# A change to a kernel

A Trainium2 kernel in Tile for eight cores. Each change is traced through the code before it is run; then its result is given, and at the end why.

## The inputs

From the reference program:

~~~python
D_MODEL = 1024
BATCH = 1
SEQ = 2048
DEPTH = 1
N_META = 16
EPS = 1e-6
A_HEADS = 4
A_DK = 128
A_DV = 128
A_CONV = 4
A_CHUNK = 64
A_WK = A_HEADS * A_DK
A_WV = A_HEADS * A_DV
B_HEADS = 4
B_DK = 128
B_DV = 128
B_CHUNK = 16
B_WK = B_HEADS * B_DK
B_WV = B_HEADS * B_DV
PROJ_SPLITS = (A_WK, A_WK, A_WV, A_HEADS, A_HEADS, A_WV, B_WK, B_WK, B_WV, B_WV, D_MODEL, D_MODEL)
PROJ_WIDTH = sum(PROJ_SPLITS)
kernel_name = 'hybrid_gdn_hgrn2_gated_merge'
_first_inputs = setup_float32
_narrow_inputs = setup_float32
~~~

The reference program's inputs, by name, type and shape, before any split over the cores:

~~~text
x: bfloat16 [1, 2048, 1024]
meta_tokens: bfloat16 [16, 1024]
norm_w: bfloat16 [1, 1024]
w_in: bfloat16 [1, 1024, 6152]
conv_w: bfloat16 [1, 4, 1536]
a_log: bfloat16 [1, 4]
dt_bias: bfloat16 [1, 4]
gnorm_a: bfloat16 [1, 128]
gnorm_b: bfloat16 [1, 128]
hgrn_lower_bounds: bfloat16 [1, 512]
w_branch_a: bfloat16 [1, 512, 1024]
w_branch_b: bfloat16 [1, 512, 1024]
w_out: bfloat16 [1, 1024, 1024]
final_norm_w: bfloat16 [1024]
~~~

## The kernel

This version passes the check below.

~~~python
import numpy as np
import ml_dtypes
from concourse import mybir
import concourse.bass as bass
BF = mybir.dt.bfloat16
F32 = mybir.dt.float32
U16 = mybir.dt.uint16
ACT = mybir.ActivationFunctionType
OP = mybir.AluOpType
GROUPS = [list(range(8))]
def input_shard_spec():
    return {}
def _tables():
    p = np.arange(128)
    r, c = p[:, None], p[None, :]
    blk = (r // 32 == c // 32) & (r % 32 < 16) & (c % 32 < 16)
    sel = np.zeros((128, 4))
    for h in range(4):
        sel[32 * h : 32 * h + 16, h] = 1
    cols = [r == c, r <= c, r > c, (r <= c) & blk, (r > c) & blk, np.ones((128, 128)), sel]
    um, lm = [], []
    for s in (2, 4, 8, 16, 32, 64, 128):
        m = (r // s == c // s) & (r % s < s // 2) & (c % s >= s // 2)
        um.append(m)
        lm.append(m.T)
    cat = lambda l: np.concatenate([np.asarray(x, np.float32) for x in l], axis=1).astype(ml_dtypes.bfloat16)
    selm = np.zeros((8, 35, 152), np.float32)
    for q in range(8):
        for m in range(16):
            selm[q, m, 132 + m] = 1
            for h in range(4):
                selm[q, m, 32 * h + m] = 1
        for j in range(3):
            selm[q, 13 + j if q == 0 else 32 + j, 149 + j] = 1
    return cat(cols), cat(um + lm), selm.astype(ml_dtypes.bfloat16)
def kernel(tc, ins, outs):
    nc = tc.nc
    V, S, G, T, SY = nc.vector, nc.scalar, nc.gpsimd, nc.tensor, nc.sync
    cbf, msk, selm = _tables()
    cbf_d = nc.inline_tensor(cbf, name="ctab")
    msk_d = nc.inline_tensor(msk, name="mtab")
    selm_d = nc.inline_tensor(selm, name="selm")
    x_d = ins["x"][0]
    out_d = outs[0][0]
    def bc(ap, shape):
        return ap.to_broadcast(shape)
    with (
        tc.sbuf_pool(name="per", bufs=1) as per,
        tc.sbuf_pool(name="wp", bufs=6) as wp,
        tc.sbuf_pool(name="tp", bufs=2) as tp,
        tc.psum_pool(name="pp", bufs=3) as pp,
        tc.psum_pool(name="sp", bufs=4) as sp,
        tc.psum_pool(name="mp", bufs=1) as mp,
    ):
        cnt = [0, "ld"]
        def stage(n):
            cnt[1] = n
        NB = {"h2": 3, "f4": 2, "h1": 3, "f2": 4, "tmp4": 2, "sf": 2, "st": 2, "lf": 2}
        def T_(shape, dt=BF, pool=per, tag=None):
            cnt[0] += 1
            n = f"{cnt[1]}_{cnt[0]}"
            if tag in NB:
                return pool.tile(shape, dt, name=n, tag=tag, bufs=NB[tag])
            if tag:
                return pool.tile(shape, dt, name=n, tag=tag)
            return pool.tile(shape, dt, name=n)
        def big():
            return T_([128, 512], F32, sp, "sc")
        ph = {"set": None, "bar": None, "cur": []}
        NOSYNC = mybir.DependencyInfo(mybir.DependencyClass.NoSync, mybir.DependencyReason.DATA)
        LE, SG, SI = "natural_log_exp_and_others", "sigmoid_and_others", "silu_and_others"
        def act(st, *args, **kw):
            if ph["set"] != st:
                bar = S.preload_act_table_set(st)
                for i in ph["cur"]:
                    tc.add_manual_dep(bar.ins, i.ins.name, NOSYNC, reason="table set")
                ph.update(set=st, bar=bar, cur=[])
            i = S.activation(*args, **kw)
            tc.add_manual_dep(i.ins, ph["bar"].ins.name, NOSYNC, reason="table set")
            ph["cur"].append(i)
            return i
        AUX = T_([35, 1024], BF, per, "A8")
        V.memset(AUX[:], 0.0)
        X = T_([128, 2, 1024])
        pid = nc.scalar.partition_id()
        for a in range(2):
            S.dma_start(out=X[:, a, :], in_=x_d[bass.ds(pid * 256 + 128 * a, 128), :])
        S.dma_start(out=AUX[32:35, :], in_=x_d[bass.ds(((pid + 7) & 7) * 256 + 253, 3), :])
        SELM = T_([35, 152])
        S.dma_start(out=SELM[:], in_=selm_d[bass.ds(pid, 1), :, :].rearrange("o r c -> (o r) c"))
        SY.dma_start(out=AUX[0:16, :], in_=ins["meta_tokens"][:, :])
        C = T_([128, cbf.shape[1]])
        SY.dma_start(out=C[:], in_=cbf_d[:, :])
        SV = T_([58, 128])
        SY.dma_start(out=SV[48:56, :], in_=ins["norm_w"][0].rearrange("(j p) -> j p", p=128))
        SY.dma_start(out=SV[0:48, :], in_=ins["conv_w"][0].rearrange("t (j p) -> (t j) p", p=128))
        G.dma_start(out=SV[56:57, :], in_=ins["gnorm_a"][:, :])
        G.dma_start(out=SV[57:58, :], in_=ins["gnorm_b"][:, :])
        WAB = T_([128, 8, 8])
        wv = ins["w_in"][0].rearrange("(k p) c -> p k c", p=128)
        G.dma_start(out=WAB[:], in_=wv[:, :, 1536:1544])
        ALDT = T_([128, 2, 4])
        G.dma_start(out=ALDT[:, 0, :], in_=ins["a_log"][0].partition_broadcast(128))
        G.dma_start(out=ALDT[:, 1, :], in_=ins["dt_bias"][0].partition_broadcast(128))
        def wload(c0):
            w = T_([128, 8, 512], BF, wp, "w")
            SY.dma_start(out=w[:], in_=wv[:, :, c0 : c0 + 512])
            return w
        Wk = wload(512)
        Wf = wload(2568)
        MK = T_([128, msk.shape[1]])
        SY.dma_start(out=MK[:], in_=msk_d[:, :])
        Wv = wload(1024)
        Wq = wload(0)
        Wbq = wload(2056)
        Wi = wload(3080)
        Wz = wload(1544)
        Wg = wload(3592)
        Wga = [wload(4104), wload(4616)]
        Wgb = [wload(5128), wload(5640)]
        def bload(name):
            w = T_([128, 4, 1024], BF, wp, "w")
            SY.dma_start(out=w[:], in_=ins[name][0].rearrange("(k p) c -> p k c", p=128))
            return w
        WBA, WBB = bload("w_branch_a"), bload("w_branch_b")
        WO = []
        for n in range(2):
            w = T_([128, 8, 512], BF, wp, "w")
            SY.dma_start(out=w[:], in_=ins["w_out"][0].rearrange("(k p) c -> p k c", p=128)[:, :, 512 * n : 512 * n + 512])
            WO.append(w)
        FNW = T_([128, 1024])
        G.dma_start(out=FNW[:], in_=ins["final_norm_w"][:].partition_broadcast(128))
        IDN, MLE, MGT, MLEB, MGTB, ONES = (C[:, 128 * i : 128 * i + 128] for i in range(6))
        SEL = C[:, 768:772]
        UM = [MK[:, 128 * i : 128 * i + 128] for i in range(7)]
        LM = [MK[:, 896 + 128 * i : 1024 + 128 * i] for i in range(7)]
        CV = T_([128, 4], F32)
        V.memset(CV[:, 0:1], 1e-6)
        V.memset(CV[:, 1:2], 128e-12)
        V.memset(CV[:, 2:3], 128e-6)
        V.memset(CV[:, 3:4], 1.0)
        SELF = T_([128, 4], F32)
        G.tensor_copy(SELF[:], SEL)
        EPS, EPSA, EPSB, ONE1 = (CV[:, i : i + 1] for i in range(4))
        stage("norm")
        SS = T_([128, 3], F32)
        V.memset(SS[:], 0.0)
        junk = T_([128, 1024], BF, tp, "h2")
        act(LE, junk[:], X[:, 0, :], ACT.Square, accum_out=SS[:, 0:1])
        junk2 = T_([128, 1024], BF, tp, "h2")
        V.scalar_tensor_tensor(junk2[:], X[:, 1, :], 1.0, X[:, 1, :], OP.mult, OP.mult, accum_out=SS[:, 1:2])
        junk3 = T_([128, 1024], BF, tp, "h2")
        act(LE, junk3[0:35, :], AUX[:, :], ACT.Square, accum_out=SS[0:35, 2:3])
        RL = T_([128, 3], F32)
        act(LE, RL[:], SS[:], ACT.Ln, bias=EPS, scale=1.0 / 1024)
        RS = T_([128, 3], F32)
        act(LE, RS[:], RL[:], ACT.Exp, scale=-0.5)
        DG = T_([128, 2, 128])
        for a in range(2):
            V.tensor_scalar(DG[:, a, :], IDN, RS[:, a : a + 1], None, OP.mult)
        SELS = T_([35, 152])
        V.tensor_scalar(SELS[:], SELM[:], RS[0:35, 2:3], None, OP.mult)
        pv = T_([128, 1024], BF, sp, "sc")
        T.transpose(pv[:, 0:58], SV[:, :], IDN[0:58, 0:58])
        SVT = T_([128, 58], F32)
        V.tensor_copy(SVT[:], pv[:, 0:58])
        CW = lambda t, j: SVT[:, 12 * t + j : 12 * t + j + 1]
        NW = lambda k: SVT[:, 48 + k : 49 + k]
        GNA, GNB = SVT[:, 56:57], SVT[:, 57:58]
        XA = T_([128, 8, 408])
        for k in range(8):
            pa = T_([128, 512], F32, sp, "sc")
            T.matmul(pa[:, 0:152], lhsT=AUX[:, 128 * k : 128 * k + 128], rhs=SELS[:, :], start=True, stop=True)
            for a in range(2):
                T.matmul(pa[:, 152 + 128 * a : 280 + 128 * a], lhsT=X[:, a, 128 * k : 128 * k + 128], rhs=DG[:, a, :], start=True, stop=True)
            if k % 2:
                S.activation(XA[:, k, :], pa[:, 0:408], ACT.Copy, scale=NW(k))
            else:
                V.tensor_scalar(XA[:, k, :], pa[:, 0:408], NW(k), None, OP.mult)
        XM = XA[:, :, 0:128]
        XT = XA[:, :, 128:408]
        def projT(w, c, off=24):
            n = 280 - off
            ps = T_([128, 512], F32, pp, "pp")
            for k in range(8):
                T.matmul(ps[:, 0:n], lhsT=w[:, k, 128 * c : 128 * c + 128], rhs=XT[:, k, off:280], start=k == 0, stop=k == 7)
            return ps
        stage("ab")
        pab = T_([128, 512], F32, mp, "mp")
        for i in range(3):
            for k in range(8):
                lt = XM[:, k, :] if i == 2 else XT[:, k, 24 + 128 * i : 152 + 128 * i]
                T.matmul(pab[:, 8 * i : 8 * i + 8], lhsT=lt, rhs=WAB[:, k, :], start=k == 0, stop=k == 7)
        pab3 = pab[:, 0:24].rearrange("p (i c) -> p i c", i=3)
        Y = T_([128, 3, 8], F32)
        V.tensor_scalar(Y[:, :, 0:4], pab3[:, :, 0:4], -1.0, None, OP.mult)
        V.tensor_tensor(Y[:, :, 4:8], pab3[:, :, 4:8], bc(ALDT[:, 1, :].unsqueeze(1), [128, 3, 4]), OP.add)
        YA = T_([128, 3, 8], F32)
        V.scalar_tensor_tensor(YA[:], Y[:], -1.0, Y[:], OP.mult, OP.max)
        act(LE, YA[:], YA[:], ACT.Exp, scale=-1.0)
        act(LE, YA[:], YA[:], ACT.Ln, bias=ONE1)
        SPL = T_([128, 3, 8], F32)
        V.scalar_tensor_tensor(SPL[:], Y[:], 0.0, YA[:], OP.max, OP.add)
        EA = T_([128, 4], F32)
        act(LE, EA[:], ALDT[:, 0, :], ACT.Exp)
        BE = T_([128, 3, 4], F32)
        act(LE, BE[:], SPL[:, :, 0:4], ACT.Exp, scale=-1.0)
        GG = T_([128, 3, 4], F32)
        V.scalar_tensor_tensor(GG[:], SPL[:, :, 4:8], -1.0, bc(EA[:].unsqueeze(1), [128, 3, 4]), OP.mult, OP.mult)
        g9 = T_([128, 9], F32)
        b9 = T_([128, 9], F32)
        for dst, src in ((g9, GG), (b9, BE)):
            V.tensor_copy(dst[:, 0:8].rearrange("p (h a) -> p a h", a=2), src[:, 0:2, :])
            tmp = T_([128, 4], F32, tp, "tmp4")
            V.tensor_tensor(tmp[:], src[:, 2, :], SEL, OP.mult)
            V.reduce_sum(dst[:, 8:9], tmp[:], axis=mybir.AxisListType.X)
        ghi = T_([128, 9])
        V.tensor_copy(ghi[:], g9[:])
        glo = T_([128, 9])
        V.tensor_tensor(glo[:], g9[:], ghi[:], OP.subtract)
        GL = T_([128, 2, 9, 128], BF, per, "A2")
        for i, gs in enumerate((ghi, glo)):
            for ch in range(9):
                (V if i == 0 and ch % 2 else G).tensor_scalar(GL[:, i, ch, :], MLEB if ch == 8 else MLE, gs[:, ch : ch + 1], None, OP.mult)
        stage("convk")
        SQ = {n: T_([128, 4, 276], BF, per, "SQ" + n) for n in "qkv"}
        def conv_proj(n, w, base):
            for h in range(4):
                ps = projT(w, h, 0)
                j = base + h
                acc = T_([128, 512], F32, tp, "f2")[:, 0:276]
                S.activation(acc, ps[:, 4:280], ACT.Copy, scale=CW(3, j))
                for t in (2, 1, 0):
                    V.scalar_tensor_tensor(acc, ps[:, 1 + t : 277 + t], CW(t, j), acc, OP.mult, OP.add)
                act(SI, SQ[n][:, h, :], acc, ACT.Silu)
        conv_proj("k", Wk, 4)
        KM = T_([128, 4, 32])
        V.memset(KM[:], 0.0)
        V.tensor_copy(KM[:, :, 0:16], SQ["k"][:, :, 0:16])
        stage("knorm")
        KR = SQ["k"][:, :, 20:276]
        K2 = T_([128, 4, 256], BF, per, "A3")
        for h in range(4):
            (V if h == 3 else G).tensor_tensor(K2[:, h, :], KR[:, h, :], KR[:, h, :], OP.mult)
        KM2 = T_([128, 128])
        KMf = KM[:].rearrange("p h t -> p (h t)")
        G.tensor_tensor(KM2[:], KMf, KMf, OP.mult)
        pn = T_([128, 512], F32, mp, "mp")
        for ch in range(8):
            h, a = divmod(ch, 2)
            T.matmul(pn[:, ch : ch + 1], lhsT=K2[:, h, 128 * a : 128 * a + 128], rhs=ONES[:, 0:1], start=True, stop=True)
        T.matmul(pn[:, 8:9], lhsT=KM2[:], rhs=ONES[:, 0:1], start=True, stop=True)
        LNK = T_([128, 9], F32)
        act(LE, LNK[:], pn[:, 0:9], ACT.Ln, bias=EPS)
        RN = T_([128, 9], F32)
        act(LE, RN[:], LNK[:], ACT.Exp, scale=-0.5)
        IRN = T_([128, 9], F32)
        act(LE, IRN[:], LNK[:], ACT.Exp, scale=0.5)
        RNB = T_([128, 9], F32)
        V.tensor_tensor(RNB[:], RN[:], b9[:], OP.mult)
        CC = T_([128, 9], F32)
        V.tensor_tensor(CC[:], RNB[:], RN[:], OP.mult)
        CCN = T_([128, 9], F32)
        V.tensor_scalar(CCN[:], CC[:], -1.0, None, OP.mult)
        def KTc(ch):
            if ch == 8:
                return KMf
            h, a = divmod(ch, 2)
            return SQ["k"][:, h, 20 + 128 * a : 148 + 128 * a]
        def QTc(ch):
            h, a = divmod(ch, 2)
            return SQ["q"][:, h, 20 + 128 * a : 148 + 128 * a]
        stage("decay")
        DT = T_([128, 9, 128], BF, per, "A4")
        EGB = T_([128, 8, 128], BF, per, "A5")
        for q in range(3):
            n = 1 if q == 2 else 4
            ps = big()
            for i in range(2):
                T.matmul(ps[:, 0 : 128 * n], lhsT=MGTB if q == 2 else MGT, rhs=GL[:, i, 4 * q : 4 * q + n, :].rearrange("p c i -> p (c i)"), start=i == 0, stop=i == 1)
            act(LE, DT[:, 4 * q : 4 * q + n, :].rearrange("p c i -> p (c i)"), ps[:, 0 : 128 * n], ACT.Exp)
        for q in range(2):
            ps = big()
            for i in range(2):
                T.matmul(ps[:], lhsT=ONES, rhs=GL[:, i, 4 * q : 4 * q + 4, :].rearrange("p c i -> p (c i)"), start=i == 0, stop=i == 1)
            act(LE, EGB[:, 4 * q : 4 * q + 4, :].rearrange("p c i -> p (c i)"), ps[:], ACT.Exp)
        pst = T_([128, 512], F32, mp, "mp")
        for ci, (m, mb) in enumerate(((MLE, MLEB), (MGT, MGTB), (ONES, None))):
            for i, gs in enumerate((ghi, glo)):
                T.matmul(pst[:, 9 * ci : 9 * ci + 8], lhsT=m, rhs=gs[:, 0:8], start=i == 0, stop=i == 1)
            if mb is not None:
                for i, gs in enumerate((ghi, glo)):
                    T.matmul(pst[:, 9 * ci + 8 : 9 * ci + 9], lhsT=mb, rhs=gs[:, 8:9], start=i == 0, stop=i == 1)
        EC = T_([128, 26], F32)
        act(LE, EC[:], pst[:, 0:26], ACT.Exp)
        EGLE, EGGT, EGT = EC[:, 0:9], EC[:, 9:18], EC[:, 18:26]
        DTC = T_([128, 9, 128])
        G.tensor_tensor(DTC[:], DT[:], bc(MLE.unsqueeze(1), [128, 9, 128]), OP.mult)
        KGT = T_([128, 9], F32)
        V.tensor_tensor(KGT[:], RN[:], EGGT, OP.mult)
        stage("Bf")
        FS = T_([128, 4, 276], F32, per, "A6")
        KA = T_([128, 4, 276])
        for h in range(4):
            ps = projT(Wf, h, 0)
            act(SG, FS[:, h, :], ps[:, 4:280], ACT.Sigmoid)
            act(SG, KA[:, h, :], ps[:, 4:280], ACT.Sigmoid, scale=-1.0)
        stage("Bq")
        QB = T_([128, 4, 256])
        for h in range(4):
            ps = projT(Wbq, h)
            act(SI, QB[:, h, :], ps[:, 0:256], ACT.Silu)
        stage("U")
        U = T_([128, 9, 128])
        L = T_([128, 9, 128])
        X0 = T_([128, 9, 128])
        X1 = T_([128, 9, 128])
        for t in (X0, X1):
            G.tensor_copy(t[:], bc(IDN.unsqueeze(1), [128, 9, 128]))
        NG = [4, 4, 1]
        for q in range(3):
            n = NG[q]
            ps = big()
            for i in range(n):
                ch = 4 * q + i
                T.matmul(ps[:, 128 * i : 128 * i + 128], lhsT=KTc(ch), rhs=KTc(ch), start=True, stop=True)
                V.scalar_tensor_tensor(U[:, ch, :], ps[:, 128 * i : 128 * i + 128], CCN[:, ch : ch + 1], DT[:, ch, :], OP.mult, OP.mult)
            pl = T_([128, 1024], BF, sp, "sc")
            for i in range(n):
                T.transpose(pl[:, 128 * i : 128 * i + 128], U[:, 4 * q + i, :], IDN)
            S.copy(L[:, 4 * q : 4 * q + n, :].rearrange("p c i -> p (c i)"), pl[:, 0 : 128 * n])
        stage("inv")
        def um(m, n):
            return bc(m.bitcast(U16).unsqueeze(1), [128, n, 128])
        for q in range(3):
            n = NG[q]
            sl = slice(4 * q, 4 * q + n)
            V.copy_predicated(X0[:, sl, :], um(UM[0], n), U[:, sl, :])
            V.copy_predicated(X1[:, sl, :], um(LM[0], n), L[:, sl, :])
        for lv in range(1, 7):
            for q in range(3):
                if q == 2 and lv > 3:
                    continue
                n = NG[q]
                sl = slice(4 * q, 4 * q + n)
                ps = big()
                for i in range(n):
                    T.matmul(ps[:, 128 * i : 128 * i + 128], lhsT=L[:, 4 * q + i, :], rhs=X0[:, 4 * q + i, :], start=True, stop=True)
                ys = T_([128, n, 128], BF, tp, f"ys{q}")
                S.copy(ys[:].rearrange("p c i -> p (c i)"), ps[:, 0 : 128 * n])
                pz = big()
                for i in range(n):
                    T.matmul(pz[:, 128 * i : 128 * i + 128], lhsT=X1[:, 4 * q + i, :], rhs=ys[:, i, :], start=True, stop=True)
                if lv < 6:
                    pzt = big()
                    for i in range(n):
                        T.matmul(pzt[:, 128 * i : 128 * i + 128], lhsT=ys[:, i, :], rhs=X1[:, 4 * q + i, :], start=True, stop=True)
                V.copy_predicated(X0[:, sl, :], um(UM[lv], n), pz[:, 0 : 128 * n].rearrange("p (c i) -> p c i", c=n))
                if lv < 6:
                    V.copy_predicated(X1[:, sl, :], um(LM[lv], n), pzt[:, 0 : 128 * n].rearrange("p (c i) -> p c i", c=n))
        stage("ktok")
        VK = T_([128, 9, 256])
        AK = T_([128, 9, 256])
        pk = T_([128, 1024], BF, sp, "sc")
        for ch in range(8):
            T.transpose(pk[:, 128 * ch : 128 * ch + 128], KTc(ch), IDN)
        pk3 = pk[:].rearrange("p (c i) -> p c i", c=8)
        V.tensor_tensor(VK[:, 0:8, 128:256], pk3, bc(EGLE[:, 0:8].unsqueeze(2), [128, 8, 128]), OP.mult)
        V.tensor_tensor(AK[:, 0:8, 128:256], pk3, bc(KGT[:, 0:8].unsqueeze(2), [128, 8, 128]), OP.mult)
        pk = T_([128, 1024], BF, sp, "sc")
        T.transpose(pk[:, 0:128], KMf, IDN)
        V.tensor_scalar(VK[:, 8, 128:256], pk[:, 0:128], EGLE[:, 8:9], None, OP.mult)
        V.tensor_scalar(AK[:, 8, 128:256], pk[:, 0:128], KGT[:, 8:9], None, OP.mult)
        stage("Bsc")
        def real(t):
            return t[:, :, 20:276]
        QK = T_([128, 4, 256], BF, per, "A7")
        G.tensor_tensor(QK[:], QB[:], real(KA), OP.mult)
        pd = T_([128, 512], F32, mp, "mp")
        for ch in range(8):
            h, a = divmod(ch, 2)
            T.matmul(pd[:, ch : ch + 1], lhsT=QK[:, h, 128 * a : 128 * a + 128], rhs=ONES[:, 0:1], start=True, stop=True)
        PD = T_([128, 8], F32)
        V.tensor_copy(PD[:], pd[:, 0:8])
        SCT = T_([128, 8, 128])
        for ch in range(8):
            G.tensor_scalar(SCT[:, ch, :], IDN, PD[:, ch : ch + 1], None, OP.mult)
        QC = QB
        V.tensor_tensor(QC[:], QB[:], real(FS), OP.mult)
        FB = real(FS)
        FM = FS[:, :, 0:16]
        for lv in range(7):
            hh = 1 << lv
            nb = 256 // (2 * hh)
            for q in range(2):
                ps = big()
                for i in range(4):
                    ch = 4 * q + i
                    h, a = divmod(ch, 2)
                    T.matmul(ps[:, 128 * i : 128 * i + 128], lhsT=KA[:, h, 20 + 128 * a : 148 + 128 * a], rhs=QC[:, h, 128 * a : 128 * a + 128], start=True, stop=True)
                V.copy_predicated(SCT[:, 4 * q : 4 * q + 4, :], um(UM[lv], 4), ps[:].rearrange("p (c i) -> p c i", c=4))
            k4 = real(KA).rearrange("p h (b s) -> p h b s", s=2 * hh)
            q4 = QC[:].rearrange("p h (b s) -> p h b s", s=2 * hh)
            f4 = FB.rearrange("p h (b s) -> p h b s", s=2)
            for h in range(4):
                G.tensor_tensor(k4[:, h, :, 0:hh], k4[:, h, :, 0:hh], bc(f4[:, h, :, 1:2], [128, nb, hh]), OP.mult)
                V.tensor_tensor(q4[:, h, :, hh : 2 * hh], q4[:, h, :, hh : 2 * hh], bc(f4[:, h, :, 0:1], [128, nb, hh]), OP.mult)
            fn = T_([128, 4, nb], F32)
            V.tensor_tensor(fn[:], f4[:, :, :, 0], f4[:, :, :, 1], OP.mult)
            FB = fn[:]
            if lv < 4:
                m4 = KA[:, :, 0:16].rearrange("p h (b s) -> p h b s", s=2 * hh)
                g4 = FM.rearrange("p h (b s) -> p h b s", s=2)
                for h in range(4):
                    G.tensor_tensor(m4[:, h, :, 0:hh], m4[:, h, :, 0:hh], bc(g4[:, h, :, 1:2], [128, 8 // hh, hh]), OP.mult)
                if lv < 3:
                    gn = T_([128, 4, 8 // hh], F32)
                    G.tensor_tensor(gn[:], g4[:, :, :, 0], g4[:, :, :, 1], OP.mult)
                    FM = gn[:]
        DC = FB.rearrange("p h a -> p (h a)")
        KBM = T_([128, 4, 32])
        G.memset(KBM[:], 0.0)
        G.tensor_copy(KBM[:, :, 0:16], KA[:, :, 0:16])
        stage("convv")
        conv_proj("v", Wv, 8)
        stage("vtok")
        VM = T_([128, 4, 32])
        V.memset(VM[:], 0.0)
        G.tensor_copy(VM[:, :, 0:16], SQ["v"][:, :, 0:16])
        pk = T_([128, 1024], BF, sp, "sc")
        for ch in range(8):
            h, a = divmod(ch, 2)
            T.transpose(pk[:, 128 * ch : 128 * ch + 128], SQ["v"][:, h, 20 + 128 * a : 148 + 128 * a], IDN)
        pk3 = pk[:].rearrange("p (c i) -> p c i", c=8)
        V.tensor_tensor(VK[:, 0:8, 0:128], pk3, bc(IRN[:, 0:8].unsqueeze(2), [128, 8, 128]), OP.mult)
        pk = T_([128, 1024], BF, sp, "sc")
        T.transpose(pk[:, 0:128], VM[:].rearrange("p h t -> p (h t)"), IDN)
        V.tensor_scalar(VK[:, 8, 0:128], pk[:, 0:128], IRN[:, 8:9], None, OP.mult)
        stage("convq")
        conv_proj("q", Wq, 0)
        stage("qe")
        QE = T_([128, 8, 256], BF, per, "A7")
        G.tensor_tensor(QE[:, :, 0:128].rearrange("p (h a) i -> p h a i", a=2), SQ["q"][:, :, 20:276].rearrange("p h (a i) -> p h a i", a=2), EGB[:].rearrange("p (h a) i -> p h a i", a=2), OP.mult)
        for ch in range(8):
            G.tensor_scalar(QE[:, ch, 128:256], IDN, EGT[:, ch : ch + 1], None, OP.mult)
        Q2 = T_([128, 4, 256])
        S.activation(Q2[:], SQ["q"][:, :, 20:276], ACT.Square, scale=float(np.sqrt(128e-6)))
        stage("uw")
        UW = T_([128, 9, 256], BF, per, "A1")
        for c0 in (8, 0, 2, 4, 6):
            n = 1 if c0 == 8 else 2
            ps = big()
            for i in range(n):
                ch = c0 + i
                T.matmul(ps[:, 256 * i : 256 * i + 256], lhsT=X0[:, ch, :], rhs=VK[:, ch, :], start=True, stop=True)
            V.tensor_tensor(UW[:, c0 : c0 + n, :], ps[:, 0 : 256 * n].rearrange("p (c i) -> p c i", c=n), bc(RNB[:, c0 : c0 + n].unsqueeze(2), [128, n, 256]), OP.mult)
        stage("scA")
        for q in range(2):
            ps = big()
            for i in range(4):
                ch = 4 * q + i
                T.matmul(ps[:, 128 * i : 128 * i + 128], lhsT=KTc(ch), rhs=QTc(ch), start=True, stop=True)
                V.scalar_tensor_tensor(AK[:, ch, 0:128], ps[:, 128 * i : 128 * i + 128], RN[:, ch : ch + 1], DTC[:, ch, :], OP.mult, OP.mult)
        stage("PM")
        PM = T_([128, 8, 256], BF, per, "A2")
        for c0 in range(0, 8, 2):
            ps = big()
            for i in range(2):
                T.matmul(ps[:, 256 * i : 256 * i + 256], lhsT=UW[:, c0 + i, 128:256], rhs=AK[:, c0 + i, :], start=True, stop=True)
            V.tensor_tensor(PM[:, c0 : c0 + 2, :].rearrange("p c i -> p (c i)"), QE[:, c0 : c0 + 2, :].rearrange("p c i -> p (c i)"), ps[:], OP.subtract)
        stage("BM")
        BA = T_([128, 8, 128], BF, per, "A3")
        M1 = T_([128, 4, 128])
        for h in range(4):
            ps = big()
            for a in range(2):
                ch = 2 * h + a
                n = 256 if a == 0 else 128
                T.matmul(ps[:, 256 * a : 256 * a + n], lhsT=AK[:, ch, 128:256], rhs=UW[:, ch, 0:n], start=True, stop=True)
            S.copy(BA[:, 2 * h : 2 * h + 2, :], ps[:].rearrange("p (a x) -> p a x", a=2)[:, :, 0:128])
            V.tensor_tensor(M1[:, h, :], QE[:, 2 * h, 128:256], ps[:, 128:256], OP.subtract)
        PAY = T_([128, 8, 384])
        ps = big()
        for h in range(4):
            km = T_([128, 128], BF, tp, "km")
            G.tensor_scalar(km[:], AK[:, 8, 128:256], SELF[:, h : h + 1], None, OP.mult)
            T.matmul(ps[:, 128 * h : 128 * h + 128], lhsT=km[:], rhs=UW[:, 8, 0:128], start=True, stop=True)
        S.copy(PAY[:, 0:4, 256:384], ps[:].rearrange("p (h x) -> p h x", h=4))
        ps = big()
        for h in range(4):
            T.matmul(ps[:, 128 * h : 128 * h + 128], lhsT=M1[:, h, :], rhs=PM[:, 2 * h + 1, 128:256], start=True, stop=True)
        S.copy(PAY[:, 0:4, 0:128], ps[:].rearrange("p (h x) -> p h x", h=4))
        ps = big()
        for h in range(4):
            T.matmul(ps[:, 128 * h : 128 * h + 128], lhsT=PM[:, 2 * h + 1, 128:256], rhs=BA[:, 2 * h, :], start=True, stop=True)
        V.tensor_tensor(PAY[:, 0:4, 128:256], BA[:].rearrange("p (h a) x -> p h a x", a=2)[:, :, 1, :], ps[:].rearrange("p (h x) -> p h x", h=4), OP.add)
        stage("Bv")
        VB = T_([128, 2, 512])
        for a in range(2):
            ps = T_([128, 512], F32, pp, "pp")
            for k in range(8):
                T.matmul(ps[:], lhsT=XT[:, k, 24 + 128 * a : 152 + 128 * a], rhs=Wi[:, k, :], start=k == 0, stop=k == 7)
            S.copy(VB[:, a, :], ps[:])
        VBM = T_([128, 512])
        ps = T_([128, 512], F32, pp, "pp")
        for k in range(8):
            T.matmul(ps[:], lhsT=XM[:, k, :], rhs=Wi[:, k, :], start=k == 0, stop=k == 7)
        S.copy(VBM[:], ps[:])
        stage("Bst")
        KTB = T_([128, 9, 128], BF, per, "A8")
        pk = T_([128, 1024], BF, sp, "sc")
        for ch in range(8):
            h, a = divmod(ch, 2)
            T.transpose(pk[:, 128 * ch : 128 * ch + 128], KA[:, h, 20 + 128 * a : 148 + 128 * a], IDN)
        S.copy(KTB[:, 0:8, :].rearrange("p c i -> p (c i)"), pk[:])
        pk = T_([128, 1024], BF, sp, "sc")
        T.transpose(pk[:, 0:128], KBM[:].rearrange("p h t -> p (h t)"), IDN)
        S.copy(KTB[:, 8, :], pk[:, 0:128])
        BB = T_([128, 8, 128])
        for q in range(2):
            ps = big()
            for i in range(4):
                ch = 4 * q + i
                h, a = divmod(ch, 2)
                T.matmul(ps[:, 128 * i : 128 * i + 128], lhsT=KTB[:, ch, :], rhs=VB[:, a, 128 * h : 128 * h + 128], start=True, stop=True)
            S.copy(BB[:, 4 * q : 4 * q + 4, :].rearrange("p c i -> p (c i)"), ps[:])
        ps = big()
        for h in range(4):
            km = T_([128, 128], BF, tp, "km")
            G.tensor_scalar(km[:], KTB[:, 8, :], SELF[:, h : h + 1], None, OP.mult)
            T.matmul(ps[:, 128 * h : 128 * h + 128], lhsT=km[:], rhs=VBM[:, 128 * h : 128 * h + 128], start=True, stop=True)
        S.copy(PAY[:, 4:8, 256:384], ps[:].rearrange("p (h x) -> p h x", h=4))
        DS = T_([128, 4], F32)
        dc2 = DC.rearrange("p (h a) -> p h a", a=2)
        V.tensor_tensor(DS[:], dc2[:, :, 0], dc2[:, :, 1], OP.mult)
        for h in range(4):
            V.tensor_scalar(PAY[:, 4 + h, 0:128], IDN, DS[:, h : h + 1], None, OP.mult)
            V.scalar_tensor_tensor(PAY[:, 4 + h, 128:256], BB[:, 2 * h, :], DC[:, 2 * h + 1 : 2 * h + 2], BB[:, 2 * h + 1, :], OP.mult, OP.add)
        stage("xch")
        RCV = T_([128, 8, 384], BF, per, "A6")
        with tc.collective(replica_groups=GROUPS, shared_outs=[RCV[:]], sems=1) as cc:
            (recv,) = cc.sems
            inc = cc.remote_dma_broadcast_einops(RCV[:], PAY[:], remote_sem=recv, rearrange="R p S f -> S p R f")
            cc.wait_inc(recv, inc, acquire=[RCV[:]])
        CH = T_([128, 8, 128], BF, per, "SQv")
        V.tensor_copy(CH[:, 0, :], RCV[:, 0, 256:384])
        for c in range(7):
            ps = T_([128, 512], F32, mp, "mp")
            T.matmul(ps[:, 0:128], lhsT=RCV[:, c, 0:128], rhs=CH[:, c, :], start=True, stop=True)
            V.tensor_tensor(CH[:, c + 1, :], RCV[:, c, 128:256], ps[:, 0:128], OP.add)
        SIN = T_([128, 8, 128], BF, per, "A5")
        with tc.collective(replica_groups=GROUPS, shared_outs=[SIN[:]], sems=1) as cc:
            (recv,) = cc.sems
            inc = cc.remote_dma_broadcast_einops(SIN[:], CH[:], remote_sem=recv, rearrange="R p S f -> S p R f")
            cc.wait_inc(recv, inc, acquire=[SIN[:]])
        stage("gate")
        ZG = T_([128, 8, 256])
        for i, w in enumerate((Wz, Wg)):
            for h in range(4):
                ps = projT(w, h)
                act(SI, ZG[:, 4 * i + h, :], ps[:, 0:256], ACT.Silu)
        GT = T_([128, 16, 256])
        for i, w in enumerate(Wga + Wgb):
            for h in range(4):
                ps = projT(w, h)
                act(SI, GT[:, 4 * i + h, :], ps[:, 0:256], ACT.Tanh, scale=0.5)
        stage("s1")
        S1 = T_([128, 8, 128], BF, per, "A4")
        ps = big()
        for h in range(4):
            T.matmul(ps[:, 128 * h : 128 * h + 128], lhsT=PM[:, 2 * h, 128:256], rhs=SIN[:, h, :], start=True, stop=True)
        V.tensor_tensor(S1[:, 0:4, :], BA[:].rearrange("p (h a) x -> p h a x", a=2)[:, :, 0, :], ps[:].rearrange("p (h x) -> p h x", h=4), OP.add)
        for h in range(4):
            V.scalar_tensor_tensor(S1[:, 4 + h, :], SIN[:, 4 + h, :], DC[:, 2 * h : 2 * h + 1], BB[:, 2 * h, :], OP.mult, OP.add)
        OINV = T_([128, 128])
        V.memset(OINV[:], 1.0 / 128)
        MIX = T_([128, 8, 256], BF, per, "A6")
        OB = T_([128, 2, 1024], BF, per, "A7")
        for a in range(2):
            stage("o")
            YT = T_([128, 8, 128], BF, tp, "h2")
            for br in range(2):
                ps = big()
                for h in range(4):
                    st = (SIN if a == 0 else S1)[:, 4 * br + h, :]
                    ch = 2 * h + a
                    o = ps[:, 128 * h : 128 * h + 128]
                    if br == 0:
                        T.matmul(o, lhsT=UW[:, ch, 0:128], rhs=AK[:, ch, 0:128], start=True, stop=False)
                        T.matmul(o, lhsT=st, rhs=PM[:, ch, 0:128], start=False, stop=True)
                    else:
                        T.matmul(o, lhsT=VB[:, a, 128 * h : 128 * h + 128], rhs=SCT[:, ch, :], start=True, stop=False)
                        T.matmul(o, lhsT=st, rhs=QC[:, h, 128 * a : 128 * a + 128], start=False, stop=True)
                o2 = T_([128, 512], BF, tp, "h1")
                S.activation(o2[:], ps[:], ACT.Square)
                pq = big()
                T.matmul(pq[:], lhsT=OINV[:], rhs=o2[:], start=True, stop=br == 1)
                if br == 0:
                    T.matmul(pq[:], lhsT=ONES, rhs=Q2[:, :, 128 * a : 128 * a + 128], start=False, stop=True)
                rr = T_([128, 512], F32, tp, "f2")
                act(LE, rr[:], pq[:], ACT.Ln, bias=EPSA if br == 0 else EPSB)
                act(LE, rr[:], rr[:], ACT.Exp, scale=-0.5)
                zr = T_([128, 4, 128], F32, tp, "f2")
                V.tensor_tensor(zr[:], rr[:].rearrange("p (h t) -> p h t", h=4), ZG[:, 4 * br : 4 * br + 4, 128 * a : 128 * a + 128], OP.mult)
                V.scalar_tensor_tensor(YT[:, 4 * br : 4 * br + 4, :].rearrange("p h t -> p (h t)"), ps[:], (GNA, GNB)[br], zr[:].rearrange("p h t -> p (h t)"), OP.mult, OP.mult)
            stage("br")
            for g in range(2):
                pa, pb = big(), big()
                for br, (pz, w) in enumerate(((pa, WBA), (pb, WBB))):
                    for i in range(4):
                        d = 4 * g + i
                        for h in range(4):
                            T.matmul(pz[:, 128 * i : 128 * i + 128], lhsT=w[:, h, 128 * d : 128 * d + 128], rhs=YT[:, 4 * br + h, :], start=h == 0, stop=h == 3)
                ta = T_([128, 4, 128], BF, tp, "h1")
                V.scalar_tensor_tensor(ta[:], GT[:, 4 * g : 4 * g + 4, 128 * a : 128 * a + 128], 1.0, pa[:].rearrange("p (d t) -> p d t", d=4), OP.add, OP.mult)
                tb = T_([128, 4, 128], BF, tp, "h1")
                V.scalar_tensor_tensor(tb[:], GT[:, 8 + 4 * g : 12 + 4 * g, 128 * a : 128 * a + 128], 1.0, pb[:].rearrange("p (d t) -> p d t", d=4), OP.add, OP.mult)
                V.tensor_tensor(MIX[:, 4 * g : 4 * g + 4, 128 * a : 128 * a + 128], ta[:], tb[:], OP.add)
            stage("wo")
            HR = T_([128, 1088], F32, tp, "f4")[:, 0:1024]
            sf = T_([128, 2], F32, tp, "sf")
            for n in range(2):
                ps = T_([128, 512], F32, pp, "pp")
                for k in range(8):
                    T.matmul(ps[:], lhsT=MIX[:, k, 128 * a : 128 * a + 128], rhs=WO[n][:, k, :], start=k == 0, stop=k == 7)
                V.scalar_tensor_tensor(HR[:, 512 * n : 512 * n + 512], ps[:], 0.5, X[:, a, 512 * n : 512 * n + 512], OP.mult, OP.add)
                jk = T_([128, 1024], BF, tp, "h2")
                S.activation(jk[:, 0:512], HR[:, 512 * n : 512 * n + 512], ACT.Square, accum_out=sf[:, n : n + 1])
            st_ = T_([128, 1], F32, tp, "st")
            V.tensor_tensor(st_[:], sf[:, 0:1], sf[:, 1:2], OP.add)
            act(LE, st_[:], st_[:], ACT.Ln, bias=EPS, scale=1.0 / 1024)
            act(LE, st_[:], st_[:], ACT.Exp, scale=-0.5)
            V.scalar_tensor_tensor(OB[:, a, :], HR, st_[:], FNW[:], OP.mult, OP.mult)
            stage("out")
            for n in range(2):
                EV = T_([128, 8, 512], BF, wp, "w")
                with tc.collective(replica_groups=GROUPS, shared_outs=[EV[:]], sems=1) as cc:
                    (recv,) = cc.sems
                    inc = cc.remote_dma_broadcast_einops(EV[:], OB[:, a, 512 * n : 512 * n + 512], remote_sem=recv, repeat="R p f -> S p R f")
                    cc.wait_inc(recv, inc, acquire=[EV[:]])
                SY.dma_start(out=out_d.rearrange("(r a p) f -> a p r f", r=8, a=2)[a][:, :, 512 * n : 512 * n + 512], in_=EV[:])
~~~

## The check

Each version is built for the chip and then run in the instruction-level simulator with its race detector on. The run must end, and the outputs must be finite and agree with the reference within bounds. A version can fail by a data race, a semaphore race, a deadlock, NaN or inf, wrong values, a read of memory that it has not written, or a refusal by the build. The simulator fills memory that was never written with NaN and refuses most reads of bytes that still belong to an earlier tile. Tile gives a tile its slot at its first write; tiles of one tag take their slots in the order in which the code first writes them, while other ready work may be reordered; a deadlock over slots is found when the kernel is built.

## Change 1, to the kernel above

~~~diff
--- before.py
+++ after.py
@@ -83,9 +83,9 @@
         V.memset(AUX[:], 0.0)
         X = T_([128, 2, 1024])
         pid = nc.scalar.partition_id()
+        S.dma_start(out=AUX[32:35, :], in_=x_d[bass.ds(((pid + 7) & 7) * 256 + 253, 3), :])
         for a in range(2):
             S.dma_start(out=X[:, a, :], in_=x_d[bass.ds(pid * 256 + 128 * a, 128), :])
-        S.dma_start(out=AUX[32:35, :], in_=x_d[bass.ds(((pid + 7) & 7) * 256 + 253, 3), :])
         SELM = T_([35, 152])
         S.dma_start(out=SELM[:], in_=selm_d[bass.ds(pid, 1), :, :].rearrange("o r c -> (o r) c"))
         SY.dma_start(out=AUX[0:16, :], in_=ins["meta_tokens"][:, :])
@@ -221,9 +221,19 @@
         GL = T_([128, 2, 9, 128], BF, per, "A2")
         for i, gs in enumerate((ghi, glo)):
             for ch in range(9):
-                (V if i == 0 and ch % 2 else G).tensor_scalar(GL[:, i, ch, :], MLEB if ch == 8 else MLE, gs[:, ch : ch + 1], None, OP.mult)
+                V.tensor_scalar(GL[:, i, ch, :], MLEB if ch == 8 else MLE, gs[:, ch : ch + 1], None, OP.mult)
         stage("convk")
         SQ = {n: T_([128, 4, 276], BF, per, "SQ" + n) for n in "qkv"}
+        DCW = T_([128, 2, 4, 4, 128])
+        def conv_pe(n, w, base, i):
+            for h in range(4):
+                ps = projT(w, h, 0)
+                pb = T_([128, 280], BF, tp, "pb")
+                S.copy(pb[:], ps[:, 0:280])
+                pc = T_([128, 512], F32, pp, "pp")
+                for t in range(4):
+                    T.matmul(pc[:, 0:276], lhsT=DCW[:, i, h, t, :], rhs=pb[:, 1 + t : 277 + t], start=t == 0, stop=t == 3)
+                act(SI, SQ[n][:, h, :], pc[:, 0:276], ACT.Silu)
         def conv_proj(n, w, base):
             for h in range(4):
                 ps = projT(w, h, 0)
@@ -234,6 +244,10 @@
                     V.scalar_tensor_tensor(acc, ps[:, 1 + t : 277 + t], CW(t, j), acc, OP.mult, OP.add)
                 act(SI, SQ[n][:, h, :], acc, ACT.Silu)
         conv_proj("k", Wk, 4)
+        for i, base in enumerate((8, 0)):
+            for h in range(4):
+                for t in range(4):
+                    G.tensor_scalar(DCW[:, i, h, t, :], IDN, CW(t, base + h), None, OP.mult)
         KM = T_([128, 4, 32])
         V.memset(KM[:], 0.0)
         V.tensor_copy(KM[:, :, 0:16], SQ["k"][:, :, 0:16])
@@ -241,10 +255,10 @@
         KR = SQ["k"][:, :, 20:276]
         K2 = T_([128, 4, 256], BF, per, "A3")
         for h in range(4):
-            (V if h == 3 else G).tensor_tensor(K2[:, h, :], KR[:, h, :], KR[:, h, :], OP.mult)
+            V.tensor_tensor(K2[:, h, :], KR[:, h, :], KR[:, h, :], OP.mult)
         KM2 = T_([128, 128])
         KMf = KM[:].rearrange("p h t -> p (h t)")
-        G.tensor_tensor(KM2[:], KMf, KMf, OP.mult)
+        V.tensor_tensor(KM2[:], KMf, KMf, OP.mult)
         pn = T_([128, 512], F32, mp, "mp")
         for ch in range(8):
             h, a = divmod(ch, 2)
@@ -332,32 +346,50 @@
         stage("inv")
         def um(m, n):
             return bc(m.bitcast(U16).unsqueeze(1), [128, n, 128])
-        for q in range(3):
-            n = NG[q]
-            sl = slice(4 * q, 4 * q + n)
-            V.copy_predicated(X0[:, sl, :], um(UM[0], n), U[:, sl, :])
-            V.copy_predicated(X1[:, sl, :], um(LM[0], n), L[:, sl, :])
-        for lv in range(1, 7):
-            for q in range(3):
-                if q == 2 and lv > 3:
-                    continue
-                n = NG[q]
-                sl = slice(4 * q, 4 * q + n)
+        def half(t, hh, second):
+            v = t.rearrange("p c (b s) -> p c b s", s=2 * hh)
+            return v[:, :, :, hh : 2 * hh] if second else v[:, :, :, 0:hh]
+        def halfm(m, n, hh, second):
+            v = m.bitcast(U16).rearrange("p (b s) -> p b s", s=2 * hh)
+            v = v[:, :, hh : 2 * hh] if second else v[:, :, 0:hh]
+            return bc(v.unsqueeze(1), [128, n, 64 // hh, hh])
+        def ph4(ps, n, hh):
+            return ps[:, 0 : 64 * n].rearrange("p (c b s) -> p c b s", c=n, s=hh)
+        YS = T_([128, 9, 128])
+        G.memset(YS[:], 0.0)
+        GR = [(0, 4), (4, 5)]
+        for c0, n in GR:
+            sl = slice(c0, c0 + n)
+            V.copy_predicated(half(X0[:, sl, :], 1, True), halfm(UM[0], n, 1, True), half(U[:, sl, :], 1, True))
+            V.copy_predicated(half(X1[:, sl, :], 1, False), halfm(LM[0], n, 1, False), half(L[:, sl, :], 1, False))
+        for lv in range(1, 6):
+            hh = 1 << lv
+            for c0, n in GR:
+                if lv > 3:
+                    n = 4
+                sl = slice(c0, c0 + n)
                 ps = big()
                 for i in range(n):
-                    T.matmul(ps[:, 128 * i : 128 * i + 128], lhsT=L[:, 4 * q + i, :], rhs=X0[:, 4 * q + i, :], start=True, stop=True)
-                ys = T_([128, n, 128], BF, tp, f"ys{q}")
-                S.copy(ys[:].rearrange("p c i -> p (c i)"), ps[:, 0 : 128 * n])
+                    T.matmul(ps[:, 64 * i : 64 * i + 64], lhsT=L[:, c0 + i, :], rhs=half(X0[:, c0 + i : c0 + i + 1, :], hh, True), start=True, stop=True)
+                S.copy(half(YS[:, sl, :], hh, True), ph4(ps, n, hh))
                 pz = big()
                 for i in range(n):
-                    T.matmul(pz[:, 128 * i : 128 * i + 128], lhsT=X1[:, 4 * q + i, :], rhs=ys[:, i, :], start=True, stop=True)
-                if lv < 6:
-                    pzt = big()
-                    for i in range(n):
-                        T.matmul(pzt[:, 128 * i : 128 * i + 128], lhsT=ys[:, i, :], rhs=X1[:, 4 * q + i, :], start=True, stop=True)
-                V.copy_predicated(X0[:, sl, :], um(UM[lv], n), pz[:, 0 : 128 * n].rearrange("p (c i) -> p c i", c=n))
-                if lv < 6:
-                    V.copy_predicated(X1[:, sl, :], um(LM[lv], n), pzt[:, 0 : 128 * n].rearrange("p (c i) -> p c i", c=n))
+                    T.matmul(pz[:, 64 * i : 64 * i + 64], lhsT=X1[:, c0 + i, :], rhs=half(YS[:, c0 + i : c0 + i + 1, :], hh, True), start=True, stop=True)
+                pzt = big()
+                for i in range(n):
+                    T.matmul(pzt[:, 64 * i : 64 * i + 64], lhsT=YS[:, c0 + i, :], rhs=half(X1[:, c0 + i : c0 + i + 1, :], hh, False), start=True, stop=True)
+                V.copy_predicated(half(X0[:, sl, :], hh, True), halfm(UM[lv], n, hh, True), ph4(pz, n, hh))
+                V.copy_predicated(half(X1[:, sl, :], hh, False), halfm(LM[lv], n, hh, False), ph4(pzt, n, hh))
+        for c0 in (0, 4):
+            ps = big()
+            for i in range(4):
+                T.matmul(ps[0:64, 64 * i : 64 * i + 64], lhsT=L[64:128, c0 + i, 0:64], rhs=X0[64:128, c0 + i, 64:128], start=True, stop=True)
+            ys = T_([64, 4, 64], BF, tp, "ys")
+            S.copy(ys[:].rearrange("p c i -> p (c i)"), ps[0:64, 0:256])
+            pz = big()
+            for i in range(4):
+                T.matmul(pz[0:64, 64 * i : 64 * i + 64], lhsT=X1[0:64, c0 + i, 0:64], rhs=ys[:, i, :], start=True, stop=True)
+            V.tensor_copy(X0[0:64, c0 : c0 + 4, 64:128], pz[0:64, 0:256].rearrange("p (c i) -> p c i", c=4))
         stage("ktok")
         VK = T_([128, 9, 256])
         AK = T_([128, 9, 256])
@@ -365,8 +397,9 @@
         for ch in range(8):
             T.transpose(pk[:, 128 * ch : 128 * ch + 128], KTc(ch), IDN)
         pk3 = pk[:].rearrange("p (c i) -> p c i", c=8)
-        V.tensor_tensor(VK[:, 0:8, 128:256], pk3, bc(EGLE[:, 0:8].unsqueeze(2), [128, 8, 128]), OP.mult)
-        V.tensor_tensor(AK[:, 0:8, 128:256], pk3, bc(KGT[:, 0:8].unsqueeze(2), [128, 8, 128]), OP.mult)
+        V.scalar_tensor_tensor(VK[:, 0:8, 128:256], pk3, -1.0, bc(EGLE[:, 0:8].unsqueeze(2), [128, 8, 128]), OP.mult, OP.mult)
+        for ch in range(8):
+            S.activation(AK[:, ch, 128:256], pk3[:, ch, :], ACT.Copy, scale=KGT[:, ch : ch + 1])
         pk = T_([128, 1024], BF, sp, "sc")
         T.transpose(pk[:, 0:128], KMf, IDN)
         V.tensor_scalar(VK[:, 8, 128:256], pk[:, 0:128], EGLE[:, 8:9], None, OP.mult)
@@ -384,7 +417,7 @@
         V.tensor_copy(PD[:], pd[:, 0:8])
         SCT = T_([128, 8, 128])
         for ch in range(8):
-            G.tensor_scalar(SCT[:, ch, :], IDN, PD[:, ch : ch + 1], None, OP.mult)
+            V.tensor_scalar(SCT[:, ch, :], IDN, PD[:, ch : ch + 1], None, OP.mult)
         QC = QB
         V.tensor_tensor(QC[:], QB[:], real(FS), OP.mult)
         FB = real(FS)
@@ -392,13 +425,17 @@
         for lv in range(7):
             hh = 1 << lv
             nb = 256 // (2 * hh)
-            for q in range(2):
-                ps = big()
-                for i in range(4):
-                    ch = 4 * q + i
-                    h, a = divmod(ch, 2)
-                    T.matmul(ps[:, 128 * i : 128 * i + 128], lhsT=KA[:, h, 20 + 128 * a : 148 + 128 * a], rhs=QC[:, h, 128 * a : 128 * a + 128], start=True, stop=True)
-                V.copy_predicated(SCT[:, 4 * q : 4 * q + 4, :], um(UM[lv], 4), ps[:].rearrange("p (c i) -> p c i", c=4))
+            ps = big()
+            ka = lambda ch: KA[:, ch // 2, 20 + 128 * (ch % 2) : 148 + 128 * (ch % 2)]
+            qc = lambda ch: QC[:, ch // 2, 128 * (ch % 2) : 128 + 128 * (ch % 2)]
+            if lv == 6:
+                for ch in range(8):
+                    T.matmul(ps[0:64, 64 * ch : 64 * ch + 64], lhsT=ka(ch)[:, 0:64], rhs=qc(ch)[:, 64:128], start=True, stop=True)
+                S.copy(SCT[0:64, :, 64:128], ps[0:64, :].rearrange("p (c i) -> p c i", c=8))
+            else:
+                for ch in range(8):
+                    T.matmul(ps[:, 64 * ch : 64 * ch + 64], lhsT=ka(ch), rhs=half(qc(ch).unsqueeze(1), hh, True), start=True, stop=True)
+                V.copy_predicated(half(SCT[:], hh, True), halfm(UM[lv], 8, hh, True), ph4(ps, 8, hh))
             k4 = real(KA).rearrange("p h (b s) -> p h b s", s=2 * hh)
             q4 = QC[:].rearrange("p h (b s) -> p h b s", s=2 * hh)
             f4 = FB.rearrange("p h (b s) -> p h b s", s=2)
@@ -422,7 +459,7 @@
         G.memset(KBM[:], 0.0)
         G.tensor_copy(KBM[:, :, 0:16], KA[:, :, 0:16])
         stage("convv")
-        conv_proj("v", Wv, 8)
+        conv_pe("v", Wv, 8, 0)
         stage("vtok")
         VM = T_([128, 4, 32])
         V.memset(VM[:], 0.0)
@@ -432,17 +469,18 @@
             h, a = divmod(ch, 2)
             T.transpose(pk[:, 128 * ch : 128 * ch + 128], SQ["v"][:, h, 20 + 128 * a : 148 + 128 * a], IDN)
         pk3 = pk[:].rearrange("p (c i) -> p c i", c=8)
-        V.tensor_tensor(VK[:, 0:8, 0:128], pk3, bc(IRN[:, 0:8].unsqueeze(2), [128, 8, 128]), OP.mult)
+        for ch in range(8):
+            S.activation(VK[:, ch, 0:128], pk3[:, ch, :], ACT.Copy, scale=IRN[:, ch : ch + 1])
         pk = T_([128, 1024], BF, sp, "sc")
         T.transpose(pk[:, 0:128], VM[:].rearrange("p h t -> p (h t)"), IDN)
         V.tensor_scalar(VK[:, 8, 0:128], pk[:, 0:128], IRN[:, 8:9], None, OP.mult)
         stage("convq")
-        conv_proj("q", Wq, 0)
+        conv_pe("q", Wq, 0, 1)
         stage("qe")
         QE = T_([128, 8, 256], BF, per, "A7")
         G.tensor_tensor(QE[:, :, 0:128].rearrange("p (h a) i -> p h a i", a=2), SQ["q"][:, :, 20:276].rearrange("p h (a i) -> p h a i", a=2), EGB[:].rearrange("p (h a) i -> p h a i", a=2), OP.mult)
         for ch in range(8):
-            G.tensor_scalar(QE[:, ch, 128:256], IDN, EGT[:, ch : ch + 1], None, OP.mult)
+            V.tensor_scalar(QE[:, ch, 128:256], IDN, EGT[:, ch : ch + 1], None, OP.mult)
         Q2 = T_([128, 4, 256])
         S.activation(Q2[:], SQ["q"][:, :, 20:276], ACT.Square, scale=float(np.sqrt(128e-6)))
         stage("uw")
@@ -453,7 +491,12 @@
             for i in range(n):
                 ch = c0 + i
                 T.matmul(ps[:, 256 * i : 256 * i + 256], lhsT=X0[:, ch, :], rhs=VK[:, ch, :], start=True, stop=True)
-            V.tensor_tensor(UW[:, c0 : c0 + n, :], ps[:, 0 : 256 * n].rearrange("p (c i) -> p c i", c=n), bc(RNB[:, c0 : c0 + n].unsqueeze(2), [128, n, 256]), OP.mult)
+            for i in range(n):
+                o, src = UW[:, c0 + i, :], ps[:, 256 * i : 256 * i + 256]
+                if i:
+                    S.activation(o, src, ACT.Copy, scale=RNB[:, c0 + i : c0 + i + 1])
+                else:
+                    V.tensor_scalar(o, src, RNB[:, c0 + i : c0 + i + 1], None, OP.mult)
         stage("scA")
         for q in range(2):
             ps = big()
@@ -466,8 +509,13 @@
         for c0 in range(0, 8, 2):
             ps = big()
             for i in range(2):
-                T.matmul(ps[:, 256 * i : 256 * i + 256], lhsT=UW[:, c0 + i, 128:256], rhs=AK[:, c0 + i, :], start=True, stop=True)
-            V.tensor_tensor(PM[:, c0 : c0 + 2, :].rearrange("p c i -> p (c i)"), QE[:, c0 : c0 + 2, :].rearrange("p c i -> p (c i)"), ps[:], OP.subtract)
+                T.matmul(ps[:, 256 * i : 256 * i + 256], lhsT=UW[:, c0 + i, 128:256], rhs=AK[:, c0 + i, :], start=True, stop=c0 % 4 == 0)
+                if c0 % 4:
+                    T.matmul(ps[:, 256 * i : 256 * i + 256], lhsT=IDN, rhs=QE[:, c0 + i, :], start=False, stop=True)
+            if c0 % 4:
+                S.copy(PM[:, c0 : c0 + 2, :].rearrange("p c i -> p (c i)"), ps[:])
+            else:
+                V.tensor_tensor(PM[:, c0 : c0 + 2, :].rearrange("p c i -> p (c i)"), QE[:, c0 : c0 + 2, :].rearrange("p c i -> p (c i)"), ps[:], OP.add)
         stage("BM")
         BA = T_([128, 8, 128], BF, per, "A3")
         M1 = T_([128, 4, 128])
@@ -478,12 +526,12 @@
                 n = 256 if a == 0 else 128
                 T.matmul(ps[:, 256 * a : 256 * a + n], lhsT=AK[:, ch, 128:256], rhs=UW[:, ch, 0:n], start=True, stop=True)
             S.copy(BA[:, 2 * h : 2 * h + 2, :], ps[:].rearrange("p (a x) -> p a x", a=2)[:, :, 0:128])
-            V.tensor_tensor(M1[:, h, :], QE[:, 2 * h, 128:256], ps[:, 128:256], OP.subtract)
+            V.tensor_tensor(M1[:, h, :], QE[:, 2 * h, 128:256], ps[:, 128:256], OP.add)
         PAY = T_([128, 8, 384])
         ps = big()
         for h in range(4):
             km = T_([128, 128], BF, tp, "km")
-            G.tensor_scalar(km[:], AK[:, 8, 128:256], SELF[:, h : h + 1], None, OP.mult)
+            V.tensor_scalar(km[:], AK[:, 8, 128:256], SELF[:, h : h + 1], None, OP.mult)
             T.matmul(ps[:, 128 * h : 128 * h + 128], lhsT=km[:], rhs=UW[:, 8, 0:128], start=True, stop=True)
         S.copy(PAY[:, 0:4, 256:384], ps[:].rearrange("p (h x) -> p h x", h=4))
         ps = big()
@@ -527,7 +575,7 @@
         ps = big()
         for h in range(4):
             km = T_([128, 128], BF, tp, "km")
-            G.tensor_scalar(km[:], KTB[:, 8, :], SELF[:, h : h + 1], None, OP.mult)
+            V.tensor_scalar(km[:], KTB[:, 8, :], SELF[:, h : h + 1], None, OP.mult)
             T.matmul(ps[:, 128 * h : 128 * h + 128], lhsT=km[:], rhs=VBM[:, 128 * h : 128 * h + 128], start=True, stop=True)
         S.copy(PAY[:, 4:8, 256:384], ps[:].rearrange("p (h x) -> p h x", h=4))
         DS = T_([128, 4], F32)
~~~

### Trace

1. The hunks, in order.
 - Loads: the AUX[32:35] DMA moves ahead of the two X loads on the Activation queue.
 - GL (tag A2): all 18 products go to VectorE.
 - convk: new DCW [128,2,4,4,128] bf16; new `conv_pe` using tag "pb" (tp, 2 slots) and two tiles of "pp" per head.
 - After conv k: 32 GpSimd writes of DCW.
 - knorm: K2 and KM2 go to VectorE.
 - inv: half-width products, a persistent YS, groups (0,4) and (4,5), a separate last level on 64 partitions, tag "ys" replacing ys0..ys2.
 - ktok: the K half of VK is negated for chunks 0..7; AK goes to ScalarE.
 - Bsc: one "sc" bank per level, second-half columns only, level 6 a plain copy.
 - convv, convq use `conv_pe`; VK's V half goes to ScalarE; the QE diagonal to VectorE.
 - uw: split between VectorE and ScalarE.
 - PM and M1: subtract becomes add; for c0 = 2, 6 QE enters through an identity matmul.
 - The two km products go to VectorE.

2. Moved load. `V.memset(AUX[:], 0.0)` and `pid = nc.scalar.partition_id()` both still precede the DMA. The memset overlaps the written rows, so the tracked dependency makes the DMA wait; rows 0..15 come from another queue and are disjoint. The readers, junk3 and the XA matmuls, follow. Closed.

3. `conv_pe` indices. `projT(w, h, 0)` gives n = 280, so `pb` [128,280] is fully written by `S.copy(pb[:], ps[:, 0:280])`. For t = 0 rhs is pb[1:277], t = 1 is 2:278, t = 3 is 4:280: each 276 wide, in bounds, the same shifts as `conv_proj`. A diagonal lhsT scales each row by its own weight. DCW loops over `enumerate((8, 0))`: i = 0 holds base 8, i = 1 base 0; calls are ("v", Wv, 8, 0) and ("q", Wq, 0, 1). They agree. Every (i,h,t) is written before the stage that reads it. Rounding the projection to bf16 adds about 2^-9 relative per term, like the other bf16 intermediates. The weights come from bf16 SV through a transpose, so the bf16 diagonal loses nothing.

4. Can "pp" deadlock? Per head: ps, then pc, with three slots. ps is released by S.copy, pc by the Silu, and pc needs only pb and DCW. Is a table-set barrier in the way? The last set before convv is SI from "Bq"; U, inv, ktok and Bsc call no `act`, so the Silu waits on no later set. "pb" with two slots is freed by the four matmuls. Weight order in wp is unchanged. No cycle.

5. Half-width algebra in inv. UM[lv] has s = 2·hh and is true only for columns in the second half of each block; LM is its transpose, with columns in the first half. `half(..., True)` takes hh:2hh. At lv = 1, hh = 2, the view of one chunk is [128,1,32,2], 64 columns, into ps[64i:64i+64]; at lv = 3, b = 8, s = 8; at lv = 5, b = 2, s = 32. `ph4` reads the same (c b s) order, and `halfm` gives [128, n, 64//hh, hh]. Shapes agree; at lv = 0 they are [128,n,64,1]. Matmul flattening of a multi-dim rhs into a 2-D output already occurs with Q2.

6. Does pzt use bad YS columns? lhsT is all of YS[:, c0+i, :], of which only second-half columns were refreshed. Row r of pzt depends on YS column r alone, and LM selects only second-half rows. First-half columns hold older finite values or the zeros of `G.memset(YS[:], 0.0)`; those rows are discarded by predication. No NaN, no unwritten read.

7. Group (4,5): n = 5 gives 320 fp32 columns, inside 512. For lv = 4, 5 `n = 4`, so chunk 8 stops after lv = 3 as before. Three "sc" tiles are live per trip, out of four. ps is read before pz is computed, and both matmul sets read X1 before its predicated update, in program order. Closed.

8. Last level. Needed is X0[0:64, 64:128] = X1ᵀ(U X0). X0 is block diagonal in 64s, so for columns 64.. only k in 64:128 counts: U[r,k] = L[k,r], lhsT = L[64:128, ., 0:64], rhs = X0[64:128, ., 64:128]. Both operands start at partition 64, the output at 0: row tile 64, column tile 0, a legal position. Next X1[0:64, ., 0:64] with ys at partition 0, correct since X1 is block diagonal. UM[6] is all ones on this quarter, so tensor_copy suffices.

9. Do row tiles collide in a bank? The Trainium skill's PSUM page says different row tiles may not write one bank at the same time. All four matmuls into ps use rows 64..127, all into pz rows 0..63, in separate slots; a bank's next tile must wait for the ScalarE or VectorE reader, which waited for the matmuls. No overlap.

10. Bsc. Eight chunks of 64 columns fill one 512-column bank. Levels 0..5 predicate half(SCT[:], hh, True) with 8 copies of the mask. Level 6 contracts over all 128 partitions with lhsT columns 0:64 and writes rows 0..63, then S.copy fills SCT[0:64, :, 64:128], exactly UM[6]. KA and QC are updated after each product, as before. The diagonal of SCT was written first by VectorE. Closed.

11. Sign. VK[:, 0:8, 128:256] is negated, so UW[:, 0:8, 128:256] is. Its readers: PM's lhsT, and BM's rhs with n = 256 at a = 0 (columns 128:256 feed M1). Both now add. Chunk 8 is not negated; UW[:, 8, 128:256] has no reader, only UW[:, 8, 0:128]. PM's later users see the same value.

12. PM accumulation. For c0 = 2: i = 0 issues start=True, stop=False, then the identity with start=False, stop=True; i = 1 follows in columns 256:512. Does i = 1's first_mm break i = 0? It clears the bank's bits, not its data, and i = 0 has no further matmul. At each identity matmul the bits of its own columns are set, so it adds. IDNᵀ·QE = QE. Correct. The c0 = 0, 4 path has stop=True at once.

13. Engine legality. No GpSimd operand added is in PSUM (DCW uses IDN and SVT, YS is SBUF). `V.scalar_tensor_tensor(VK..., pk3, -1.0, bc(EGLE...))` has one PSUM input. ScalarE Copy with a [128,1] scale matches the operand form the ScalarE page allows. New views have three free dims at most. UW and PM readers on two engines share a bank; Tile serialises same-bank pairs. Writes to PSUM come only from TensorE, fp32.

14. Space. Added: DCW 8192, YS 2304, pb 2·560, ys 2·512; removed: ys0, ys1 4096 and ys2 512; net about 8032 B. The rest: per about 115104, tp about 31424, wp 49152, so 195680 before and about 203712 after. The SBUF page of the Trainium skill gives about 208 KiB usable, 212992 B; about 9 KiB is left.

15. Weighing. No fault was found. The riskiest new access is the 64-partition level: row tile 64 matmuls and the partial X0 write, closed by `lhsT=L[64:128, c0 + i, 0:64], rhs=X0[64:128, c0 + i, 64:128]` sharing a start partition and by separate banks. What remains is an unseen builder limit on the four-dimensional predicated views, or the space margin. The forecast is a pass.

Verdict before the run: it passes the check (chance of passing: 86 in 100).

### Result

The version passed the check.

## Why change 1 passed

A near version deadlocked:

~~~text
concourse.bass_interp.DeadlockException: Deadlock detected!
Tile ld_18_155 (needed by I-156, InstDMACopy from kernel.py::107) is waiting for a slot of tag 'w' of pool 'wp' (bufs=6); all of that tag's slots are held by ld_11_141, ld_12_143, ld_14_147, ld_15_149, ld_16_151, ld_17_153.
Tile BM_230_1311 (needed by I-1312, InstTensorScalarPtr from kernel.py::534) is waiting for a slot of tag 'km' of pool 'tp' (bufs=2); all of that tag's slots are held by BM_228_1305, BM_229_1308.
If the tiles on a line above must be live at the same time, raise bufs= for their tag or give some of them another tag.
[cut]
~~~

From that version to this one:

~~~diff
--- before.py
+++ after.py
@@ -225,5 +225,5 @@
         stage("convk")
         SQ = {n: T_([128, 4, 276], BF, per, "SQ" + n) for n in "qkv"}
-        DCW = T_([128, 2, 4, 4, 128], BF, wp, "w")
+        DCW = T_([128, 2, 4, 4, 128])
         def conv_pe(n, w, base, i):
             for h in range(4):
~~~

The riskiest point is where `DCW` gets its slot. `conv_pe` cannot write `pc` before `DCW` is written, and the "pp" tiles take slots in code order: `ps`, `pc`, then the next head's `ps`. All heads of `Wv` must be projected before its "w" slot is free.

Here `DCW = T_([128, 2, 4, 4, 128])` has its own memory in `per`, so its GpSimd writes wait only for `IDN` and `CW`.

The near version put it in `wp`, tag "w". Counting `T_` calls, the holders are `Wv` (ld_11), `Wq`, `Wi`, `Wz`, `Wg` and `Wga[0]` (ld_17); `Wk`, `Wf` and `Wbq` are gone. The waiter ld_18 is `Wga[1]`. `DCW` is first written after all 16 weight tiles, so it queues behind ld_18. Then `Wv` waits for `pc`, `pc` for `DCW`, `DCW` for slots behind ld_18, and ld_18 for a release. The other five holders cannot give one either: their projections go through "pp" tiles that come after this `pc`. The message names the holders; that `DCW` closes the loop follows from the code and the one-line diff.

The "km" line is likely a consequence: the two held `km` tiles wait for matmuls on `UW`, which needs `SQ["v"]`. The deciding rule, first writes in code order per tag, is in the check's text; the message shows only which tiles hold slots and which wait.

The trace in hindsight. The forecast was right. Step 4 decided it: three "pp" slots, `pc` needing "only pb and DCW", "Weight order in wp is unchanged". It never named the pool of `DCW`, the point on which the near version deadlocked, so the real risk was closed only by implication.

Step 13 is false in "UW and PM readers on two engines share a bank": each PM bank has one reader, `S.copy` for c0 = 2, 6 and VectorE for 0, 4; of these two stages, only UW banks with n = 2 have two. Its "Writes to PSUM come only from TensorE, fp32" holds for the matmuls only: the kernel's transposes into `pv`, `pl` and `pk` write bf16.

Step 14's net of 8032 B recounts exactly from unpadded sizes; with slots padded to 32 B, as in its other totals, `pb` takes 2·576 and the net is 8064 B. The pass settles its space doubt and step 15's doubt over the predicated views for this build and simulator; no chip run is shown.

To carry over. When a change adds a constant tile to a kernel whose weights stream through a shared tag, check which tag the tile takes: if it queues behind later weights, and its reader must finish before the earlier weights whose slots they need are released, the slots deadlock.
